# A change to a kernel

A Trainium2 kernel in raw Bass. Each change is traced through the code before it is run; then its result is given, and at the end why.

## The inputs

From the reference program:

~~~python
D_MODEL = 1024
BATCH = 1
SEQ = 2048
DEPTH = 1
HEAD_DIM = 64
N_HEADS_A = 8
N_HEADS_B = 8
WIDTH_A = N_HEADS_A * HEAD_DIM
WIDTH_B = N_HEADS_B * HEAD_DIM
MIX_WIDTH = WIDTH_A + WIDTH_B
IN_SIZES = (WIDTH_A, WIDTH_A, WIDTH_A, WIDTH_B, WIDTH_B, WIDTH_B, MIX_WIDTH)
IN_COLS = sum(IN_SIZES)
DILATED_CONFIGS = ((128, 1), (512, 4), (2048, 16))
BLK = 128
N_BUCKETS = 32
MAX_DISTANCE = 2048
LN_EPS = 1e-5
DEEPNORM_ALPHA = (2.0 * DEPTH) ** 0.25
DEEPNORM_BETA = (8.0 * DEPTH) ** -0.25
kernel_name = "hybrid_dilated_stickbreaking_deepnorm"
_drawn_inputs = setup_inputs
def setup_inputs(seed: int = 0) -> dict:
    key = jax.random.key(seed)
    ks = jax.random.split(key, 10)
    x = jax.random.normal(ks[0], (BATCH, SEQ, D_MODEL), jnp.float32)
    ln0_g = 1.0 + 0.02 * jax.random.normal(ks[1], (D_MODEL,), jnp.float32)
    ln0_b = 0.02 * jax.random.normal(ks[2], (D_MODEL,), jnp.float32)
    col_scale = np.ones((IN_COLS,), np.float32)
    offs = np.concatenate([[0], np.cumsum(IN_SIZES)])
    col_scale[offs[2]:offs[3]] = DEEPNORM_BETA
    col_scale[offs[5]:offs[6]] = DEEPNORM_BETA
    w_in = (jax.random.normal(ks[3], (DEPTH, D_MODEL, IN_COLS), jnp.float32)
            * (D_MODEL ** -0.5) * jnp.asarray(col_scale))
    w_out = (jax.random.normal(ks[4], (DEPTH, MIX_WIDTH, D_MODEL), jnp.float32)
             * (MIX_WIDTH ** -0.5) * DEEPNORM_BETA)
    b_out = 0.02 * jax.random.normal(ks[5], (DEPTH, D_MODEL), jnp.float32)
    ln_g = 1.0 + 0.02 * jax.random.normal(ks[6], (DEPTH, D_MODEL), jnp.float32)
    ln_b = 0.02 * jax.random.normal(ks[7], (DEPTH, D_MODEL), jnp.float32)
    rel_bias = 0.5 * jax.random.normal(ks[8], (N_BUCKETS, N_HEADS_A), jnp.float32)
    return {"x": x, "ln0_g": ln0_g, "ln0_b": ln0_b, "w_in": w_in, "w_out": w_out,
            "b_out": b_out, "ln_g": ln_g, "ln_b": ln_b, "rel_bias": rel_bias}
def setup_inputs(seed=0):
    import zlib
    import numpy as np
    out = dict(_drawn_inputs(seed))
    spreads = {}
    factors = {'ln0_b': 2.73, 'b_out': 3.228, 'ln_g': 2.74, 'ln_b': 2.868, 'rel_bias': 8.0}
    for name, (base, spread) in spreads.items():
        noise = np.random.default_rng([zlib.crc32(name.encode()), seed]).standard_normal(out[name].shape)
        drawn = base * np.exp(spread * noise) if base else spread * noise
        out[name] = __import__('jax').numpy.asarray(drawn.astype(out[name].dtype))
    for name, factor in factors.items():
        out[name] = (out[name] * factor).astype(out[name].dtype)
    return out
~~~

## The kernel

This version passes the check below. Parts that the changes do not touch are left out, as marked.

~~~python
from contextlib import ExitStack
import numpy as np
import concourse.bass as bass
from concourse import mybir
F32 = mybir.dt.float32
F32R = mybir.dt.float32r
ALU = mybir.AluOpType
ACT = mybir.ActivationFunctionType
T = 2048
D = 1024
DH = 64
HEADS = 8
WIDTH = HEADS * DH
IN_COLS = 6 * WIDTH + 2 * WIDTH
GATE_COL = 6 * WIDTH
P = 128
KD = D // P
TB = T // P
CH = 512
NCH = T // CH
QB = CH // P
DILATIONS = (1, 4, 16)
# ... lines 23 to 25 left out
TOE = 3 * P
# ... lines 27 to 29 left out
SCALE = DH ** -0.5
ROW = DH + 2
def at(it, per_turn, n):
    return it * per_turn + n
def bucket_onehot():
    oh = np.zeros((N_BUCKETS + 1, 3, TOE), np.float32)
    max_exact = N_BUCKETS // 2
    for c, dil in enumerate(DILATIONS):
        for u in range(TOE):
            delta = 2 * P - 1 - u
            if 0 <= delta <= BAND:
# ... lines 41 to 43 left out
                else:
                    n = np.float32(dist)
                    b = max_exact + int(np.float32(np.log(n / np.float32(max_exact))
                                                   / np.log(MAX_DISTANCE / max_exact)
                                                   * (N_BUCKETS - max_exact)))
                    b = min(b, N_BUCKETS - 1)
                oh[b, c, u] = 1.0
            else:
# ... lines 52 to 58 stand in the diff
def stick_mask():
    m = np.zeros((P, CH), np.float32)
# ... lines 61 to 63 left out
class Memory:
    def __init__(self, nc, stack):
        self.nc, self.stack = nc, stack
    def sb(self, name, shape, dtype=F32):
        return self.stack.enter_context(self.nc.sbuf_tensor(name, shape, dtype))
    def ps(self, name, shape=(P, CH)):
        return self.stack.enter_context(self.nc.psum_tensor(name, list(shape), F32))
    def ring(self, name, n, shape, dtype=F32):
        return [self.sb(f"{name}{i}", shape, dtype) for i in range(n)]
    def banks(self, name, n):
        return [self.ps(f"{name}{i}") for i in range(n)]
    def sems(self, name, n):
        return [self.sem(f"{name}{i}") for i in range(n)]
    def sem(self, name):
        return self.stack.enter_context(self.nc.semaphore(name))
def norm_phase(nc, x, ln_g, ln_b, rel_bias, onehot, xhat_d, toe_d, ident, h_hi, h_lo):
    GROUPS = 2
    TILES = 4 * GROUPS
# ... lines 82 to 226 left out
SEGMENTS = (("qk", 0, 0, 8), ("qk", 3 * WIDTH, 2 * WIDTH, 8), ("gate", GATE_COL, 0, 8),
# ... lines 228 to 230 left out
    before = 0
    for kind, _, row, tiles in SEGMENTS:
        yield kind, row, tiles // 2, before
        before += tiles
def projection_phase(nc, w_tiles, qk_hi_d, qk_lo_d, gate_d, va_d, vb_d, ident, h_hi, h_lo):
    TILES = 2
    STEPS = TILES * NCH
    V_TILES = 24
    with ExitStack() as stack:
# ... lines 240 to 371 left out
        def _(dve):
# ... lines 373 to 389 left out
            for kind, row, turns, before in segments():
                base = before * NCH
                def turn(it):
                    for s in range(STEPS):
                        j, ch = divmod(s, NCH)
                        cols = slice(ch * CH, (ch + 1) * CH)
                        step = base + at(it, STEPS, s + 1)
                        if ch == 0:
                            dve.wait_ge(lo_stored[j], 16 * before + at(it, 32, 32))
                        if kind == "qk":
                            dve.wait_ge(first_done, step)
                            dve.tensor_tensor(st_lo[j][:, cols], acc[s % 4][:],
                                              st_hi[j][:, cols].bitcast(F32),
                                              ALU.subtract).then_inc(second_done, 1)
                        elif kind == "gate":
                            dve.wait_ge(first_done, step)
                            dve.tensor_tensor(st_lo[j][:, cols].bitcast(F32), acc[s % 4][:],
                                              st_hi[j][:, cols].bitcast(F32),
                                              ALU.mult).then_inc(second_done, 1)
                        else:
                            dve.wait_ge(proj_done, 2 * NCH + step)
                            dve.wait_ge(vtp_done, step - V_TILES * NCH)
# ... lines 412 to 419 left out
                    for it in range(turns):
                        turn(it)
# ... lines 422 to 428 stand in the diff
    STEPS = len(UNITS) * QB
    GROUPS = TURN_HEADS * NCH
    W_SLOTS = 16
    TRANSPOSE_LAG, HIGH_LAG, LOW_LAG, VALUES_LAG = 7, 8, 8, 11
# ... lines 433 to 447 stand in the diff
        WT_hi = m.ring("WT_hi", 4, [P, CH], F32R)
        WT_lo = m.ring("WT_lo", 4, [P, CH], F32R)
# ... lines 450 to 468 stand in the diff
        def first_block(j, g, c):
            return j if c == g else 0
        def turn_index(u):
            return u * QB
        def group_index(par, g):
# ... lines 474 to 497 stand in the diff
                sp.dma_start(y_d[bass.ds(at(it, TURN_HEADS, par) * DH + WIDTH, DH), g * CH:(g + 1) * CH],
# ... lines 499 to 536 stand in the diff
                                   ALU.mult).then_inc(y_done, 1)
            with pool.Fori(0, TURNS) as it:
                differences(it, 0)
                apply_gate(it, 0, 0)
                differences(it, 1)
                for g in range(1, NCH):
                    apply_gate(it, 0, g)
                for g in range(NCH):
                    apply_gate(it, 1, g)
        @block.tensor
# ... lines 547 to 559 stand in the diff
                k = slice(c * CH, c * CH + width)
                pe.matmul(z_ps[n % 2][:, 0:width], q_hi2[par][:, q], k_both[par][:, k],
                          start=True, stop=False)
                pe.matmul(z_ps[n % 2][:, 0:width], q_lo0[par][:, q], k_both[par][:, k],
                          start=False, stop=True).then_inc(z_done, 1)
            def transpose_block(it, u, j):
# ... lines 566 to 570 left out
                for i in range(first_block(j, g, c), QB):
                    last = pe.transpose(t_ps[n % 4][:, i * P:(i + 1) * P],
                                        W[(turn_index(u) + i) % W_SLOTS][:, j * P:(j + 1) * P], ident[:])
                last.then_inc(t_done, 1)
            def values(it, u, j):
                par, g, c = UNITS[u]
                n = turn_index(u) + j
# ... lines 578 to 583 stand in the diff
                cols = slice(first_block(j, g, c) * P, CH)
                pe.wait_ge(lo_done, 4 + at(it, STEPS, n + 1))
                last = (c, j) == (0, QB - 1)
                pe.matmul(o[:, cols], dv[par][:, c * QB + j, :], WT_hi[n % 4][:, cols],
                          start=False, stop=False)
                pe.matmul(o[:, cols], dv[par][:, c * QB + j, :], WT_lo[n % 4][:, cols],
                          start=False, stop=last).then_inc(av_done, 1)
# ... lines 591 to 598 left out
        @block.scalar
# ... lines 600 to 607 stand in the diff
                width = keys(i, g, c)
# ... lines 609 to 612 left out
            def high_part(it, u, j):
                par, g, c = UNITS[u]
                n = turn_index(u) + j
                cols = slice(first_block(j, g, c) * P, CH)
                act.wait_ge(t_done, W_SLOTS + at(it, STEPS, n + 1))
                act.wait_ge(av_done, at(it, STEPS, n + 1))
                act.activation(WT_hi[n % 4][:, cols], t_ps[n % 4][:, cols], ACT.Copy).then_inc(hi_done, 1)
            def copy_low(it, u):
# ... lines 621 to 624 left out
                act.activation(o_low[n % 2][:], o_ps[g % 2][DH:P, :], ACT.Copy).then_inc(low_copied, 1)
# ... lines 626 to 635 left out
        def _(dve):
# ... lines 637 to 643 stand in the diff
                width = keys(i, g, c)
# ... lines 645 to 653 left out
                dve.tensor_tensor_scan(W[n % W_SLOTS][:, 0:width][:, ::-1], w[n % 4][:, 0:width][:, ::-1],
                                       above[:, ::-1], first, ALU.mult, ALU.max).then_inc(scan_done, 1)
            def low_part(it, u, j):
                par, g, c = UNITS[u]
                n = turn_index(u) + j
                cols = slice(first_block(j, g, c) * P, CH)
                dve.wait_ge(hi_done, at(it, STEPS, n + 1))
                dve.wait_ge(av_done, at(it, STEPS, n + 1))
                dve.tensor_tensor(WT_lo[n % 4][:, cols], t_ps[n % 4][:, cols],
                                  WT_hi[n % 4][:, cols].bitcast(F32), ALU.subtract).then_inc(lo_done, 1)
            def add_halves(it, u):
                par, g, c = UNITS[u]
                n = group_index(par, g)
                dve.wait_ge(low_copied, 2 + at(it, GROUPS, n + 1))
# ... lines 668 to 680 stand in the diff
                        scan(it, s // QB, s % QB)
                    if 0 <= s - LOW_LAG < STEPS:
                        low_part(it, (s - LOW_LAG) // QB, (s - LOW_LAG) % QB)
# ... lines 684 to 699 stand in the diff
                for idx, r, n in tiles[a:a + size]:
                    nk = 1 if n == 0 else 2
                    bunch.append((c, idx, r, n, nk, col))
                    col += nk * P
                out.append((bunch, col))
        return out
    BUNCHES = make_bunches()
# ... lines 707 to 724 stand in the diff
        PT_lo = m.ring("PT_lo", PART_SLOTS, [P, CH], F32R)
        o_low = m.ring("oa_low", 2, [P, 4, DH])
        rows = m.ring("rows", 2, [P, 3, NTILE, ROW])
        moved = m.sb("moved", [P, 2, NTILE, ROW])
# ... lines 729 to 732 left out
        factor = m.sb("factor", [P, 3, NTILE])
        y_pos = m.sb("y_pos", [P, TB, P])
        term = m.sb("term", [P, TB, DH])
        gate = m.sb("gate_a", [P, T])
        y_out = m.ring("ya_out", 2, [P, CH])
# ... lines 738 to 746 stand in the diff
        rows_moved, rows_back = m.sem("rows_moved"), m.sem("rows_back")
        passed = m.sem("a_passed")
# ... lines 749 to 785 stand in the diff
                    sp.dma_start(y_d[bass.ds(pair * P, P), ch * CH:(ch + 1) * CH],
                                 y_out[ch % 2][:]).then_inc(y_stored[ch % 2], 16)
            def load_gate(pair):
# ... lines 789 to 800 stand in the diff
                    sp.dma_start(moved[:, c - 1, :, :],
                                 move_d[c - 1][par][:, :].rearrange("(n p) x -> p n x", p=P)) \
# ... lines 803 to 815 stand in the diff
                move(PAIRS - 1, par)
            finish(PAIRS - 1)
            for i in range(2):
# ... lines 819 to 832 stand in the diff
                    q0 = r + d * P * n
                    k0 = r + d * P * (n - nk + 1)
                    q = slice(q0, q0 + d * (P - 1) + 1, d)
                    k = slice(k0, k0 + d * (nk * P - 1) + 1, d)
                    out = s_ps[b % 2][:, col:col + nk * P]
                    pe.matmul(out, q_hi2[par][:, q], k_both[par][:, k], start=True, stop=False)
                    last = pe.matmul(out, q_lo0[par][:, q], k_both[par][:, k], start=False, stop=True)
                last.then_inc(s_done, 1)
            def transpose_weights(it, b):
# ... lines 842 to 844 left out
                for col in range(0, width, P):
                    last = pe.transpose(t_ps[b % 2][:, col:col + P], prob[b % SCORE_SLOTS][:, col:col + P], ident[:])
                last.then_inc(pt_done, 1)
            def values(it, b):
# ... lines 849 to 855 stand in the diff
                    for kb in range(nk):
                        w = slice(col + kb * P, col + (kb + 1) * P)
                        vk = v[c][par][:, idx - nk + 1 + kb, :]
# ... lines 859 to 867 stand in the diff
                                            y_pos[:, ch * 4 + j, :], ident[:])
                    last.then_inc(y_done, 1)
            def turn(it, pair_before):
                for s in range(STEPS + LAG_V):
# ... lines 872 to 877 left out
                    if s == PAIR_AT and pair_before is not None:
                        transpose_pair(pair_before)
# ... lines 880 to 886 stand in the diff
            act.sem_inc(low_copied, 2)
            def weights(it, b):
                par, bunch = b // NB, BUNCHES[b % NB][0]
                act.wait_ge(min_done, 2 + at(it, STEPS, b + 1))
                act.wait_ge(pt_done, at(it, STEPS, b + 1))
                for c, idx, r, n, nk, col in bunch:
                    last = act.activation(prob[b % SCORE_SLOTS][:, col:col + nk * P], neg_s[b % SCORE_SLOTS][:, col:col + nk * P],
                                          ACT.Exp, scale=-1.0, bias=rows[par][:, c, idx, DH:DH + 1],
                                          accum_out=rows[par][:, c, idx, DH + 1:DH + 2])
                last.then_inc(exp_done, 1)
            def high_part(it, b):
# ... lines 898 to 900 left out
                act.activation(PT_hi[b % PART_SLOTS][:, 0:width], t_ps[b % 2][:, 0:width], ACT.Copy).then_inc(hi_done, 1)
            def copy_low(it, par, bank, b):
                n = par * OBANKS + bank
                act.wait_ge(pv_done, PART_SLOTS + at(it, STEPS, b + 1))
                act.wait_ge(rows_done, at(it, 2 * OBANKS, n + 1))
                src = o_ps[n % 2][:].rearrange("p (i a d) -> p i a d", i=4, a=2)
                act.activation(o_low[n % 2][:], src[:, :, 1, :], ACT.Copy).then_inc(low_copied, 1)
# ... lines 908 to 927 left out
            exp_weights(PAIRS - 1, 1)
        @block.vector
        def _(dve):
            dve.sem_inc(min_done, 2)
# ... lines 932 to 939 stand in the diff
                    dve.wait_ge(bias_loaded[par], at(it, 48, 48))
                    if not (isinstance(it, int) and it == 0):
                        dve.wait_ge(merged, 1 + at(it, 2, par - 1))
# ... lines 943 to 945 left out
                for c, idx, r, n, nk, col in bunch:
                    last = dve.tensor_tensor_reduce(
# ... lines 948 to 950 left out
                last.then_inc(min_done, 1)
            def low_part(it, b):
# ... lines 953 to 955 left out
                dve.tensor_tensor(PT_lo[b % PART_SLOTS][:, 0:width], t_ps[b % 2][:, 0:width],
                                  PT_hi[b % PART_SLOTS][:, 0:width].bitcast(F32), ALU.subtract).then_inc(lo_done, 1)
            def add_halves(it, par, bank, b):
# ... lines 959 to 965 stand in the diff
                t = rows[par][:, 0, :, :] if c == 0 else moved[:, c - 1, :, :]
# ... lines 967 to 970 left out
            def weigh_maxima(it, par):
# ... lines 972 to 974 left out
                for c in range(3):
                    last = dve.tensor_tensor(diff[:, c, :], neg_m[:], stat(par, c, 0), ALU.subtract)
                last.then_inc(diff_done, 1)
            def weigh_sums(it, par):
                dve.wait_ge(exp_small, at(it, 2, par + 1))
                for c in range(3):
                    last = dve.tensor_tensor(den[:, c, :], weight[:, c, :], stat(par, c, 1), ALU.mult)
                step(last, it, par, 3)
                step(dve.tensor_tensor(neg_m[:], den[:, 0, :], den[:, 1, :], ALU.add), it, par, 4)
                step(dve.tensor_tensor(neg_m[:], neg_m[:], den[:, 2, :], ALU.add), it, par, 5)
                step(dve.reciprocal(den[:, 0, :], neg_m[:]), it, par, 6)
# ... lines 986 to 998 stand in the diff
                        minima(it, s)
# ... lines 1000 to 1007 left out
                    if s == WEIGH_AT and before is not None:
                        weigh_maxima(before, 1)
                    if s == WEIGH_AT + 1 + NB:
                        weigh_sums(it, 0)
# ... lines 1012 to 1024 stand in the diff
                h = at(it, 2, par)
                pool.wait_ge(weigh_done, h + 1)
                if par == 0:
                    pool.wait_ge(y_done, at(it, NCH, NCH))
                out = y_pos[:, :, par * DH:(par + 1) * DH]
                for c in range(3):
                    src = rows[par][:, 0, :, 0:DH] if c == 0 else moved[:, c - 1, :, 0:DH]
                    share = factor[:, c, :].unsqueeze(2).broadcast_to([P, TB, DH])
                    if c == 0:
                        pool.tensor_tensor(out, src, share, ALU.mult).then_inc(pool_step, 1)
                    else:
                        pool.tensor_tensor(term[:], src, share, ALU.mult).then_inc(pool_step, 1)
                        pool.wait_ge(pool_step, h * 4 + 2 * c)
                        last = pool.tensor_tensor(out, out, term[:], ALU.add)
                        if c == 1:
                            last.then_inc(pool_step, 1)
                            pool.wait_ge(pool_step, h * 4 + 3)
# ... lines 1042 to 1050 stand in the diff
    HALVES = D // CH
    STEPS = TURN_TILES * HALVES
    with ExitStack() as stack:
        m = Memory(nc, stack)
# ... lines 1055 to 1072 left out
        wo_loaded, tile_loaded = m.sems("wo_loaded", 2), m.sems("tile_loaded", 2)
        rows_loaded, rows_ready = m.sem("rows_loaded"), m.sem("rows_ready")
        wo_hi_done, wo_split = m.sem("wo_hi_done"), m.sem("wo_split")
        y_hi_done, y_split = m.sem("y_hi_done"), m.sem("y_split")
        base_step, base_done = m.sem("base_step"), m.sem("base_done")
        mm_done, sum_done, stats_done, mv_done = (m.sem("out_mm_done"), m.sem("u_done"),
                                                  m.sem("stats4_done"), m.sem("mv4_done"))
        var_done, rstd_done, norm_step, res_done = (m.sem("var4_done"), m.sem("rstd4_done"),
# ... lines 1081 to 1173 left out
        def _(dve):
# ... lines 1175 to 1208 left out
            def split_wo(k):
# ... lines 1210 to 1212 left out
                dve.tensor_tensor(wo_lo[:, k, :], wo_raw[k % 2][:], wo_hi[:, k, :].bitcast(F32),
                                  ALU.subtract).then_inc(wo_split, 1)
# ... lines 1215 to 1228 left out
def build(nc, x, ln0_g, ln0_b, w_tiles, w_out, b_out, ln_g, ln_b, rel_bias, onehot, selector, mask, out):
    xhat_d = nc.dram_tensor("xhat_d", [T, D], F32)
    toe_d = nc.dram_tensor("toe_d", [3, HEADS, P, TOE], F32)
    qk_hi_d = nc.dram_tensor("qk_hi_d", [4 * WIDTH, T], F32)
    qk_lo_d = nc.dram_tensor("qk_lo_d", [4 * WIDTH, T], F32)
    gate_d = nc.dram_tensor("gate_d", [2 * WIDTH, T], F32)
    va_d = nc.dram_tensor("va_d", [HEADS, T, 2, DH], F32)
    vb_d = nc.dram_tensor("vb_d", [T + 1, WIDTH], F32)
    y_d = nc.dram_tensor("y_d", [2 * WIDTH, T], F32)
    with ExitStack() as stack:
        ident = stack.enter_context(nc.sbuf_tensor("ident", [P, P], F32))
        with ExitStack() as front:
            h_hi = front.enter_context(nc.sbuf_tensor("h_hi", [P, KD, T], F32R))
# ... lines 1242 to 1249 stand in the diff
    cols = [w[:, c:c + tiles * P] for _, c, _, tiles in SEGMENTS]
    w = np.concatenate(cols, axis=1).reshape(KD, P, W_TILES, P)
    return np.ascontiguousarray(np.asarray(x)[0]), np.ascontiguousarray(w.transpose(2, 1, 0, 3))
# ... lines 1253 to 1272 left out
~~~

## The check

Each version is built for the chip and then run in the instruction-level simulator with its race detector on. The run must end, and the outputs must be finite and agree with the reference within bounds. A version can fail by a data race, a semaphore race, a deadlock, NaN or inf, wrong values, a read of memory that it has not written, or a refusal by the build. The simulator fills memory that was never written with NaN and refuses most reads of bytes that still belong to an earlier tile. The race detector takes semaphore waits and drains, with what follows from them, as order. Queue order serves between TensorE's matmuls and transposes, except in the row-tile case below; on another engine it does not order a compute instruction's write after an earlier compute instruction's read, whatever the distance. It also counts as data races, when nothing orders them, two engines on one PSUM bank and 32-partition quadrant, reads included; two matmuls from different row tiles of one tiling mode into one bank and quadrant; and two Pool instructions in which different Q7 cores both read or both write the same 16 partitions, the cores being counted from each operand's start partition. A wait on an engine's compute instruction covers its earlier compute instructions. Most reads of SBUF or PSUM bytes last written under another tensor's name are refused, padding included.

## Change 1, to the kernel above

~~~diff
--- before.py
+++ after.py
@@ -52,7 +52,7 @@
                 oh[N_BUCKETS, c, u] = 1.0
     return oh.reshape(N_BUCKETS + 1, 3 * TOE)
 def block_selector():
-    sel = np.zeros((P, T), np.float32)
+    sel = np.zeros((TB, T), np.float32)
     for b in range(TB):
         sel[b, b * P:(b + 1) * P] = 1.0
     return sel
@@ -422,7 +422,28 @@
                 else:
                     with dve.Fori(0, turns) as it:
                         turn(it)
-def stick_phase(nc, qk_hi_d, qk_lo_d, gate_d, vb_d, selector, mask, ident, y_d):
+class HeadTiles:
+    QK_LOADS = 5
+    def __init__(self, nc, stack):
+        m = Memory(nc, stack)
+        self.k_both = m.ring("k_both", 2, [P, T], F32R)
+        self.q_hi2 = m.ring("q_hi2", 2, [P, T], F32R)
+        self.q_lo0 = m.ring("q_lo0", 2, [P, T], F32R)
+        self.bias = m.ring("bias", 2, [P, 3, 2 * P])
+        self.qk_loaded, self.bias_loaded = m.sems("a_qk_loaded", 2), m.sems("bias_loaded", 2)
+    def qk_pieces(self, qk_hi_d, qk_lo_d, q, k, par, cols=slice(0, T)):
+        parts = ((self.k_both, 0, qk_hi_d, k), (self.k_both, DH, qk_lo_d, k),
+                 (self.q_hi2, 0, qk_hi_d, q), (self.q_hi2, DH, qk_hi_d, q), (self.q_lo0, 0, qk_lo_d, q))
+        return [(tile[par][half:half + DH, cols].bitcast(F32), src[bass.ds(row, DH), cols])
+                for tile, half, src, row in parts]
+    def load_dilated(self, sp, qk_hi_d, qk_lo_d, toe_d, head, par):
+        for dst, src in self.qk_pieces(qk_hi_d, qk_lo_d, head * DH, head * DH + WIDTH, par):
+            sp.dma_start(dst, src).then_inc(self.qk_loaded[par], 16)
+        for c in range(3):
+            flat = toe_d[c, bass.ds(head, 1), :, :].rearrange("o a b -> o (a b)")
+            band = flat[:, P - 1:P - 1 + P * (TOE - 1)].rearrange("o (i u) -> (o i) u", u=TOE - 1)
+            sp.dma_start(self.bias[par][:, c, :], band[:, 0:2 * P]).then_inc(self.bias_loaded[par], 16)
+def stick_phase(nc, heads, qk_hi_d, qk_lo_d, gate_d, vb_d, toe_d, selector, mask, ident, y_d):
     TURN_HEADS = 2
     TURNS = HEADS // TURN_HEADS
     UNITS = [(par, g, c) for par in range(TURN_HEADS) for g in range(NCH) for c in range(g, -1, -1)]
@@ -433,15 +454,13 @@
     Q_ROW, K_ROW = 2 * WIDTH, 3 * WIDTH
     with ExitStack() as stack:
         m = Memory(nc, stack)
-        k_both = m.ring("k_both", 2, [P, T], F32R)
-        q_hi2 = m.ring("q_hi2", 2, [P, T], F32R)
-        q_lo0 = m.ring("q_lo0", 2, [P, T], F32R)
+        k_both, q_hi2, q_lo0 = heads.k_both, heads.q_hi2, heads.q_lo0
         v_cur = m.ring("v_cur", 2, [P, TB, DH])
         v_prev = m.ring("v_prev", 2, [P, TB, DH])
         v_diff = m.sb("v_diff", [P, TB, DH])
         dv = m.ring("dv", 2, [P, TB, 2 * DH], F32R)
         v_end = m.ring("v_end", 2, [TB, DH])
-        v_end2 = m.ring("v_end2", 2, [P, 2 * DH], F32R)
+        v_end2 = m.ring("v_end2", 2, [TB, 2 * DH], F32R)
         gate = m.ring("gate", 2, [DH, T])
         w = m.ring("w", 4, [P, CH])
         W = m.ring("W", W_SLOTS, [P, CH])
@@ -450,19 +469,23 @@
         o_low = m.ring("o_low", 2, [DH, CH])
         y_sum = m.ring("y_sum", 2, [DH, CH])
         y_out = m.ring("y_out", 2, [DH, CH])
-        sel_f = m.sb("sel_f", [P, T])
-        sel = m.sb("sel", [P, T], F32R)
+        sel_f = m.sb("sel_f", [TB, T])
+        sel = m.sb("sel", [TB, T], F32R)
+        zeros = m.sb("zeros", [P, CH])
         ones_above = m.sb("ones_above", [P, CH])
         z_ps, t_ps, o_ps = m.banks("z_ps", 2), m.banks("wt_ps", 4), m.banks("o_ps", 2)
-        loaded, y_stored = m.sems("b_loaded", 2), m.sems("b_y_stored", 2)
-        const_loaded, zeros_set, sel_done = m.sem("b_const_loaded"), m.sem("b_zeros_set"), m.sem("sel_done")
+        first_loaded, v_loaded, rest_loaded = (m.sems("b_first_loaded", 2), m.sems("b_v_loaded", 2),
+                                               m.sems("b_rest_loaded", 2))
+        y_stored = m.sems("b_y_stored", 2)
+        sel_loaded, mask_loaded, sel_done = m.sem("sel_loaded"), m.sem("mask_loaded"), m.sem("sel_done")
+        zeros_set, pool_zeros_set = m.sem("b_zeros_set"), m.sem("b_pool_zeros_set")
         pool_passed = m.sem("b_pool_passed")
         dv_step, dv_done = m.sem("dv_step"), m.sem("dv_done")
         z_done, w_done, scan_done = m.sem("z_done"), m.sem("w_done"), m.sem("scan_done")
         t_done, hi_done, lo_done = m.sem("wt_done"), m.sem("wt_hi_done"), m.sem("wt_lo_done")
         av_done, low_copied, sum_done, y_done = (m.sem("b_av_done"), m.sem("o_low_copied"),
                                                  m.sem("y_sum_done"), m.sem("b_y_done"))
-        LOADS = 10
+        QK, V, REST = HeadTiles.QK_LOADS, 3, HeadTiles.QK_LOADS + 1
         block = stack.enter_context(nc.Block())
         def keys(i, g, c):
             return P * (i + 1) if c == g else CH
@@ -474,24 +497,22 @@
             return par * NCH + g
         @block.sync
         def _(sp):
-            sp.dma_start(sel_f[:], selector).then_inc(const_loaded, 16)
-            sp.dma_start(ones_above[:], mask).then_inc(const_loaded, 16)
-            def load(head, par):
-                q, k = head * DH + Q_ROW, head * DH + K_ROW
-                pieces = [(k_both[par][0:DH, :].bitcast(F32), qk_hi_d[bass.ds(k, DH), :]),
-                          (k_both[par][DH:P, :].bitcast(F32), qk_lo_d[bass.ds(k, DH), :]),
-                          (q_hi2[par][0:DH, :].bitcast(F32), qk_hi_d[bass.ds(q, DH), :]),
-                          (q_hi2[par][DH:P, :].bitcast(F32), qk_hi_d[bass.ds(q, DH), :]),
-                          (q_lo0[par][0:DH, :].bitcast(F32), qk_lo_d[bass.ds(q, DH), :]),
-                          (v_cur[par][:], vb_d[1:T + 1, bass.ds(head * DH, DH)]
-                           .rearrange("(b p) d -> p b d", p=P)),
-                          (v_prev[par][:], vb_d[0:T, bass.ds(head * DH, DH)]
-                           .rearrange("(b p) d -> p b d", p=P)),
-                          (v_end[par][:], vb_d[P:T + 1:P, bass.ds(head * DH, DH)]),
-                          (gate[par][:], gate_d[bass.ds(head * DH + WIDTH, DH), :])]
-                assert len(pieces) == LOADS - 1
+            def load_first(head, par):
+                for dst, src in heads.qk_pieces(qk_hi_d, qk_lo_d, head * DH + Q_ROW, head * DH + K_ROW,
+                                                par, slice(0, CH)):
+                    sp.dma_start(dst, src).then_inc(first_loaded[par], 16)
+            def load_rest(head, par):
+                for dst, src in ((v_cur[par][:], vb_d[1:T + 1, bass.ds(head * DH, DH)]
+                                  .rearrange("(b p) d -> p b d", p=P)),
+                                 (v_prev[par][:], vb_d[0:T, bass.ds(head * DH, DH)]
+                                  .rearrange("(b p) d -> p b d", p=P)),
+                                 (v_end[par][:], vb_d[P:T + 1:P, bass.ds(head * DH, DH)])):
+                    sp.dma_start(dst, src).then_inc(v_loaded[par], 16)
+                pieces = heads.qk_pieces(qk_hi_d, qk_lo_d, head * DH + Q_ROW, head * DH + K_ROW, par,
+                                         slice(CH, T))
+                pieces.append((gate[par][:], gate_d[bass.ds(head * DH + WIDTH, DH), :]))
                 for dst, src in pieces:
-                    sp.dma_start(dst, src).then_inc(loaded[par], 16)
+                    sp.dma_start(dst, src).then_inc(rest_loaded[par], 16)
             def store(it, par, g):
                 n = group_index(par, g)
                 sp.wait_ge(y_done, 2 + at(it, GROUPS, n + 1))
@@ -499,38 +520,50 @@
                              y_out[n % 2][:]).then_inc(y_stored[n % 2], 16)
             sp.sem_inc(y_stored[0], 16)
             sp.sem_inc(y_stored[1], 16)
-            for par in range(TURN_HEADS):
-                load(par, par)
+            load_first(0, 0)
+            sp.dma_start(ones_above[:], mask).then_inc(mask_loaded, 16)
+            sp.dma_start(sel_f[:], selector).then_inc(sel_loaded, 16)
+            load_rest(0, 0)
+            load_first(1, 1)
+            load_rest(1, 1)
             with sp.Fori(0, TURNS - 1) as it:
                 for par in range(TURN_HEADS):
                     for g in range(NCH):
                         store(it, par, g)
-                    load(at(it, TURN_HEADS, TURN_HEADS + par), par)
+                    load_first(at(it, TURN_HEADS, TURN_HEADS + par), par)
+                    load_rest(at(it, TURN_HEADS, TURN_HEADS + par), par)
             for par in range(TURN_HEADS):
                 for g in range(NCH):
                     store(TURNS - 1, par, g)
+                if par == 0:
+                    heads.load_dilated(sp, qk_hi_d, qk_lo_d, toe_d, 0, 0)
             for par in range(2):
                 sp.wait_ge(y_stored[par], 16 + 16 * TURNS * GROUPS // 2)
         @block.gpsimd
         def _(pool):
             pool.sem_inc(y_done, 2)
-            pool.wait_ge(zeros_set, 5)
+            pool.memset(zeros[:], 0.0).then_inc(pool_zeros_set, 1)
+            pool.wait_ge(pool_zeros_set, 1)
+            pool.memset(q_lo0[1][DH:P, :].bitcast(F32), 0.0).then_inc(pool_zeros_set, 1)
+            pool.wait_ge(pool_zeros_set, 2)
             def differences(it, par):
-                pool.wait_ge(loaded[par], at(it, 16 * (LOADS - 1), 16 * (LOADS - 1)))
+                pool.wait_ge(v_loaded[par], at(it, 16 * V, 16 * V))
                 n = at(it, 2 * 4, 4 * par)
                 pool.tensor_tensor(v_diff[:], v_prev[par][:], v_cur[par][:], ALU.subtract).then_inc(dv_step, 1)
-                pool.tensor_copy(v_end2[par][0:TB, 0:DH], v_end[par][:]).then_inc(dv_step, 1)
+                pool.tensor_copy(v_end2[par][:, 0:DH], v_end[par][:]).then_inc(dv_step, 1)
                 pool.wait_ge(dv_step, n + 2)
                 pool.sem_inc(pool_passed, 1)
                 pool.tensor_copy(dv[par][:, :, 0:DH], v_diff[:]).then_inc(dv_step, 1)
-                pool.tensor_tensor(v_end2[par][0:TB, DH:2 * DH], v_end[par][:],
-                                   v_end2[par][0:TB, 0:DH].bitcast(F32), ALU.subtract).then_inc(dv_step, 1)
+                pool.tensor_tensor(v_end2[par][:, DH:2 * DH], v_end[par][:],
+                                   v_end2[par][:, 0:DH].bitcast(F32), ALU.subtract).then_inc(dv_step, 1)
                 pool.wait_ge(dv_step, n + 4)
                 pool.tensor_tensor(dv[par][:, :, DH:2 * DH], v_diff[:],
                                    dv[par][:, :, 0:DH].bitcast(F32), ALU.subtract).then_inc(dv_done, 1)
                 pool.wait_ge(dv_done, at(it, 2, par + 1))
             def apply_gate(it, par, g):
                 n = group_index(par, g)
+                if g == 0:
+                    pool.wait_ge(rest_loaded[par], at(it, 16 * REST, 16 * REST))
                 pool.wait_ge(sum_done, 2 + at(it, GROUPS, n + 1))
                 pool.wait_ge(y_stored[n % 2], at(it, 16 * GROUPS // 2, 16 * (n // 2 + 1)))
                 pool.tensor_tensor(y_out[n % 2][:], y_sum[n % 2][:], gate[par][:, g * CH:(g + 1) * CH],
@@ -547,13 +580,15 @@
         def _(pe):
             pe.sem_inc(t_done, W_SLOTS)
             pe.sem_inc(av_done, 4)
-            pe.wait_ge(zeros_set, 5)
-            pe.wait_ge(sel_done, 1)
+            pe.wait_ge(zeros_set, 1)
+            pe.wait_ge(pool_zeros_set, 2)
             def scores(it, u, i):
                 par, g, c = UNITS[u]
                 n = turn_index(u) + i
                 if (g, c, i) == (0, 0, 0):
-                    pe.wait_ge(loaded[par], at(it, 16 * (LOADS - 1), 16 * (LOADS - 1)))
+                    pe.wait_ge(first_loaded[par], at(it, 16 * QK, 16 * QK))
+                if (g, c, i) == (1, 1, 0):
+                    pe.wait_ge(rest_loaded[par], at(it, 16 * REST, 16 * REST))
                 pe.wait_ge(w_done, at(it, STEPS, n + 1))
                 width = keys(i, g, c)
                 q = slice(g * CH + i * P, g * CH + (i + 1) * P)
@@ -578,6 +613,7 @@
                 o = o_ps[g % 2]
                 if (c, j) == (g, 0):
                     if g == 0:
+                        pe.wait_ge(sel_done, 1)
                         pe.wait_ge(dv_done, at(it, 2, par + 1))
                     pe.wait_ge(sum_done, at(it, GROUPS, group_index(par, g) + 1))
                     pe.matmul(o[:], v_end2[par][:], sel[:, g * CH:(g + 1) * CH], start=True, stop=False)
@@ -600,8 +636,6 @@
         def _(act):
             act.sem_inc(w_done, 2)
             act.sem_inc(low_copied, 2)
-            act.wait_ge(const_loaded, 32)
-            act.activation(sel[:], sel_f[:], ACT.Copy).then_inc(sel_done, 1)
             def survive(it, u, i):
                 par, g, c = UNITS[u]
                 n = turn_index(u) + i
@@ -637,7 +671,6 @@
             dve.sem_inc(scan_done, 4)
             dve.sem_inc(lo_done, 4)
             dve.sem_inc(sum_done, 2)
-            dve.wait_ge(const_loaded, 32)
             def scan(it, u, i):
                 par, g, c = UNITS[u]
                 n = turn_index(u) + i
@@ -668,13 +701,11 @@
                 dve.wait_ge(y_done, at(it, GROUPS, n + 1))
                 dve.tensor_tensor(y_sum[n % 2][:], o_ps[g % 2][0:DH, :], o_low[n % 2][:],
                                   ALU.add).then_inc(sum_done, 1)
-            zeros = sel_f
-            for par in range(2):
-                dve.memset(q_lo0[par][DH:P, :].bitcast(F32), 0.0).then_inc(zeros_set, 1)
-                dve.memset(v_end2[par][:].bitcast(F32), 0.0).then_inc(zeros_set, 1)
-            dve.wait_ge(sel_done, 1)
-            dve.memset(zeros[:, 0:CH], 0.0).then_inc(zeros_set, 1)
-            dve.wait_ge(zeros_set, 5)
+            dve.memset(q_lo0[0][DH:P, :].bitcast(F32), 0.0).then_inc(zeros_set, 1)
+            dve.wait_ge(sel_loaded, 16)
+            dve.tensor_copy(sel[:], sel_f[:]).then_inc(sel_done, 1)
+            dve.wait_ge(mask_loaded, 16)
+            dve.wait_ge(pool_zeros_set, 1)
             with dve.Fori(0, TURNS) as it:
                 for s in range(STEPS + VALUES_LAG + 2):
                     if s < STEPS:
@@ -684,16 +715,17 @@
                     u, i = divmod(s - VALUES_LAG - 1, QB)
                     if u >= 0 and i == QB - 1 and UNITS[u][2] == 0:
                         add_halves(it, u)
-def dilated_phase(nc, qk_hi_d, qk_lo_d, gate_d, va_d, toe_d, ident, y_d):
+def dilated_phase(nc, heads, qk_hi_d, qk_lo_d, gate_d, va_d, toe_d, ident, y_d):
     TURN_HEADS = 2
     PAIRS = HEADS // TURN_HEADS
     NTILE = TB
+    ORDER = (2, 1, 0)
     def tiles_of(c):
         per = TB // DILATIONS[c]
         return [(r * per + n, r, n) for r in range(DILATIONS[c]) for n in range(per)]
     def make_bunches():
         out = []
-        for c in range(3):
+        for c in ORDER:
             tiles, size = tiles_of(c), (4 if c == 2 else 2)
             for a in range(0, NTILE, size):
                 col, bunch = 0, []
@@ -707,18 +739,17 @@
     NB = len(BUNCHES)
     STEPS = TURN_HEADS * NB
     OBANKS = 3 * NTILE // 4
+    def bank_of(c, idx):
+        return ORDER.index(c) * (NTILE // 4) + idx // 4
     LAG_T, LAG_H, LAG_L, LAG_V, LAG_O = 2, 2, 2, 3, 4
-    WEIGH_AT, PAIR_AT = 5, 14
+    WEIGH_AT, PAIR_AT = 2, 11
     SCORE_SLOTS, PART_SLOTS = 4, 4
     BANKS_AFTER = [[bank for bank in range(OBANKS)
-                    if (bank // 4, bank % 4 * 4 + 3) in [t[:2] for t in bunch]] for bunch, _ in BUNCHES]
+                    if bank in [bank_of(t[0], t[1]) for t in bunch if t[1] % 4 == 3]] for bunch, _ in BUNCHES]
     with ExitStack() as stack:
         m = Memory(nc, stack)
-        k_both = m.ring("ka_both", 2, [P, T], F32R)
-        q_hi2 = m.ring("qa_hi2", 2, [P, T], F32R)
-        q_lo0 = m.ring("qa_lo0", 2, [P, T], F32R)
+        k_both, q_hi2, q_lo0, bias = heads.k_both, heads.q_hi2, heads.q_lo0, heads.bias
         v = [m.ring(f"va{c}_", 2, [P, TB, 2 * DH], F32R) for c in range(3)]
-        bias = m.ring("bias", 2, [P, 3, 2 * P])
         neg_s = m.ring("neg_s", SCORE_SLOTS, [P, CH])
         prob = m.ring("prob", SCORE_SLOTS, [P, CH])
         PT_hi = m.ring("PT_hi", PART_SLOTS, [P, CH], F32R)
@@ -738,9 +769,9 @@
         s_ps, t_ps = m.banks("s_ps", 2), m.banks("pt_ps", 2)
         o_ps, y_ps = m.banks("oa_ps", 2), m.banks("y_ps", 2)
         move_d = [[nc.dram_tensor(f"move{c}{i}_d", [T, ROW], F32) for i in range(2)] for c in (1, 2)]
-        loaded, bias_loaded = m.sems("a_loaded", 2), m.sems("bias_loaded", 2)
+        qk_loaded, bias_loaded = heads.qk_loaded, heads.bias_loaded
+        v_loaded = [m.sems(f"va{c}_loaded", 2) for c in range(3)]
         gate_loaded = m.sem("gate_a_loaded")
-        zeros_set = m.sem("a_zeros_set")
         s_done, min_done, exp_done = m.sem("s_done"), m.sem("min_done"), m.sem("exp_done")
         pt_done, hi_done, lo_done = m.sem("pt_done"), m.sem("pt_hi_done"), m.sem("pt_lo_done")
         pv_done, low_copied, rows_done = m.sem("pv_done"), m.sem("oa_low_copied"), m.sem("rows_done")
@@ -749,37 +780,29 @@
         small, diff_done, weigh_done = m.sem("small_step"), m.sem("diff_done"), m.sem("weigh_done")
         exp_small = m.sem("exp_small")
         pool_step, merged = m.sem("pool_step"), m.sem("merged")
+        last_step, last_merged = m.sem("last_step"), m.sem("last_merged")
         y_done, gated = m.sem("y_transposed"), m.sem("gated")
         y_stored = m.sems("a_y_stored", 2)
-        LOADS = 13
+        V_LOADS = (2, 4, 2)
         MOVES = 5
         SMALL = 6
         block = stack.enter_context(nc.Block())
         @block.sync
         def _(sp):
-            def load(head, par):
-                q, k = head * DH, head * DH + WIDTH
-                pieces = [(k_both[par][0:DH, :].bitcast(F32), qk_hi_d[bass.ds(k, DH), :]),
-                          (k_both[par][DH:P, :].bitcast(F32), qk_lo_d[bass.ds(k, DH), :]),
-                          (q_hi2[par][0:DH, :].bitcast(F32), qk_hi_d[bass.ds(q, DH), :]),
-                          (q_hi2[par][DH:P, :].bitcast(F32), qk_hi_d[bass.ds(q, DH), :]),
-                          (q_lo0[par][0:DH, :].bitcast(F32), qk_lo_d[bass.ds(q, DH), :])]
+            def load_values(head, par):
                 src = va_d[bass.ds(head, 1), :, :, :].rearrange("o t a d -> (o t) (a d)")
+                for r in (0, 8):
+                    sp.dma_start(v[2][par][:, r:r + 8, :].bitcast(F32),
+                                 src.rearrange("(p r) x -> p r x", r=16)[:, r:r + 8, :]) \
+                        .then_inc(v_loaded[2][par], 16)
+                for r in range(4):
+                    sp.dma_start(v[1][par][:, 4 * r:4 * r + 4, :].bitcast(F32),
+                                 src.rearrange("(n p r) x -> r p n x", p=P, r=4)[r]) \
+                        .then_inc(v_loaded[1][par], 16)
                 for p in (0, DH):
-                    pieces.append((v[0][par][p:p + DH].bitcast(F32),
-                                   src.rearrange("(n p) x -> p n x", p=P)[p:p + DH]))
-                for r in range(4):
-                    pieces.append((v[1][par][:, 4 * r:4 * r + 4, :].bitcast(F32),
-                                   src.rearrange("(n p r) x -> r p n x", p=P, r=4)[r]))
-                for r in (0, 8):
-                    pieces.append((v[2][par][:, r:r + 8, :].bitcast(F32),
-                                   src.rearrange("(p r) x -> p r x", r=16)[:, r:r + 8, :]))
-                for dst, piece in pieces:
-                    sp.dma_start(dst, piece).then_inc(loaded[par], 16)
-                for c in range(3):
-                    flat = toe_d[c, bass.ds(head, 1), :, :].rearrange("o a b -> o (a b)")
-                    band = flat[:, P - 1:P - 1 + P * (TOE - 1)].rearrange("o (i u) -> (o i) u", u=TOE - 1)
-                    sp.dma_start(bias[par][:, c, :], band[:, 0:2 * P]).then_inc(bias_loaded[par], 16)
+                    sp.dma_start(v[0][par][p:p + DH].bitcast(F32),
+                                 src.rearrange("(n p) x -> p n x", p=P)[p:p + DH]) \
+                        .then_inc(v_loaded[0][par], 16)
             def finish(pair):
                 for ch in range(NCH):
                     sp.wait_ge(gated, 2 + at(pair, NCH, ch + 1))
@@ -789,12 +812,13 @@
                 sp.dma_start(gate[:], gate_d[bass.ds(pair * P, P), :]).then_inc(gate_loaded, 16)
             def move(it, par):
                 h = at(it, 2, par)
-                sp.wait_ge(rows_done, 2 + at(it, 2 * OBANKS, (par + 1) * OBANKS))
+                sp.wait_ge(rows_done, 2 + at(it, 2 * OBANKS, par * OBANKS + bank_of(2, NTILE - 1) + 1))
+                sp.dma_start(move_d[1][par][:, :].rearrange("(p r) x -> p r x", r=DILATIONS[2]),
+                             rows[par][:, 2, :, :]).then_inc(rows_moved, 16)
+                sp.wait_ge(rows_done, 2 + at(it, 2 * OBANKS, par * OBANKS + bank_of(1, NTILE - 1) + 1))
                 out = move_d[0][par][:, :].rearrange("(n p r) x -> r p n x", p=P, r=DILATIONS[1])
                 for r in range(DILATIONS[1]):
                     sp.dma_start(out[r], rows[par][:, 1, 4 * r:4 * r + 4, :]).then_inc(rows_moved, 16)
-                sp.dma_start(move_d[1][par][:, :].rearrange("(p r) x -> p r x", r=DILATIONS[2]),
-                             rows[par][:, 2, :, :]).then_inc(rows_moved, 16)
                 sp.wait_ge(merged, h + 1)
                 sp.wait_ge(rows_moved, h * (16 * MOVES) + 16 * MOVES)
                 for c in (1, 2):
@@ -803,13 +827,16 @@
                         .then_inc(rows_back, 16)
             sp.sem_inc(y_stored[0], 16)
             sp.sem_inc(y_stored[1], 16)
-            load(0, 0)
-            load(1, 1)
+            load_values(0, 0)
+            heads.load_dilated(sp, qk_hi_d, qk_lo_d, toe_d, 1, 1)
+            load_values(1, 1)
             load_gate(0)
             with sp.Fori(0, PAIRS - 1) as it:
                 for par in range(2):
                     move(it, par)
-                    load(at(it, 2, 2 + par), par)
+                    sp.wait_ge(rows_done, 2 + at(it, 2 * OBANKS, (par + 1) * OBANKS))
+                    heads.load_dilated(sp, qk_hi_d, qk_lo_d, toe_d, at(it, 2, 2 + par), par)
+                    load_values(at(it, 2, 2 + par), par)
                 finish(it)
                 load_gate(at(it, 1, 1))
             for par in range(2):
@@ -819,14 +846,13 @@
                 sp.wait_ge(y_stored[i], 16 + 16 * PAIRS * NCH // 2)
         @block.tensor
         def _(pe):
-            pe.wait_ge(zeros_set, 2)
             pe.sem_inc(pt_done, SCORE_SLOTS)
             pe.sem_inc(pv_done, PART_SLOTS)
             pe.sem_inc(y_done, NCH)
             def scores(it, b):
                 par, bunch = b // NB, BUNCHES[b % NB][0]
                 if b % NB == 0:
-                    pe.wait_ge(loaded[par], at(it, 16 * LOADS, 16 * LOADS))
+                    pe.wait_ge(qk_loaded[par], at(it, 16 * HeadTiles.QK_LOADS, 16 * HeadTiles.QK_LOADS))
                 pe.wait_ge(min_done, at(it, STEPS, b + 1))
                 for c, idx, r, n, nk, col in bunch:
                     d = DILATIONS[c]
@@ -849,7 +875,9 @@
                 par, bunch = b // NB, BUNCHES[b % NB][0]
                 pe.wait_ge(lo_done, 2 + at(it, STEPS, b + 1))
                 for c, idx, r, n, nk, col in bunch:
-                    bank = par * OBANKS + c * 4 + idx // 4
+                    bank = par * OBANKS + bank_of(c, idx)
+                    if idx == 0:
+                        pe.wait_ge(v_loaded[c][par], at(it, 16 * V_LOADS[c], 16 * V_LOADS[c]))
                     if idx % 4 == 0:
                         pe.wait_ge(rows_done, at(it, 2 * OBANKS, bank + 1))
                     out = o_ps[bank % 2][:, (idx % 4) * P:(idx % 4 + 1) * P]
@@ -859,9 +887,11 @@
                         pe.matmul(out, PT_hi[b % PART_SLOTS][:, w], vk, start=(kb == 0), stop=False)
                         last = pe.matmul(out, PT_lo[b % PART_SLOTS][:, w], vk, start=False, stop=(kb == nk - 1))
                 last.then_inc(pv_done, 1)
-            def transpose_pair(pair):
-                pe.wait_ge(merged, 1 + at(pair, 2, 2))
+            def transpose_pair(pair, last_pair=False):
+                pe.wait_ge(merged, 1 + at(pair, 2, 1 if last_pair else 2))
                 for ch in range(NCH):
+                    if last_pair:
+                        pe.wait_ge(last_merged, ch + 1)
                     pe.wait_ge(gated, at(pair, NCH, ch + 1))
                     for j in range(4):
                         last = pe.transpose(y_ps[ch % 2][:, j * P:(j + 1) * P],
@@ -880,7 +910,7 @@
             turn(0, None)
             with pe.Fori(1, PAIRS) as it:
                 turn(it, it - 1)
-            transpose_pair(PAIRS - 1)
+            transpose_pair(PAIRS - 1, last_pair=True)
         @block.scalar
         def _(act):
             act.sem_inc(exp_done, SCORE_SLOTS)
@@ -932,8 +962,6 @@
             dve.sem_inc(lo_done, 2)
             dve.sem_inc(rows_done, 2)
             dve.sem_inc(gated, 2)
-            for par in range(2):
-                dve.memset(q_lo0[par][DH:P, :].bitcast(F32), 0.0).then_inc(zeros_set, 1)
             def minima(it, b):
                 par, bunch = b // NB, BUNCHES[b % NB][0]
                 if b % NB == 0:
@@ -959,7 +987,7 @@
                 n = par * OBANKS + bank
                 dve.wait_ge(low_copied, 2 + at(it, 2 * OBANKS, n + 1))
                 src = o_ps[n % 2][:].rearrange("p (i a d) -> p i a d", i=4, a=2)
-                c, quad = divmod(bank, 4)
+                c, quad = ORDER[bank // 4], bank % 4
                 dve.tensor_tensor(rows[par][:, c, 4 * quad:4 * quad + 4, 0:DH], src[:, :, 0, :],
                                   o_low[n % 2][:], ALU.add).then_inc(rows_done, 1)
             def stat(par, c, k):
@@ -986,13 +1014,31 @@
                 dve.wait_ge(merged, at(it, 2, par + 1))
                 dve.tensor_tensor(factor[:], weight[:], den[:, 0, :].unsqueeze(1).broadcast_to([P, 3, NTILE]),
                                   ALU.mult).then_inc(weigh_done, 1)
-            def apply_gate(pair):
-                dve.wait_ge(gate_loaded, at(pair, 16, 16))
-                for ch in range(NCH):
-                    dve.wait_ge(y_done, NCH + at(pair, NCH, ch + 1))
-                    dve.wait_ge(y_stored[ch % 2], at(pair, 16 * NCH // 2, 16 * (ch // 2 + 1)))
-                    dve.tensor_tensor(y_out[ch % 2][:], y_ps[ch % 2][:], gate[:, ch * CH:(ch + 1) * CH],
-                                      ALU.mult).then_inc(gated, 1)
+            def apply_gate(pair, ch):
+                if ch == 0:
+                    dve.wait_ge(gate_loaded, at(pair, 16, 16))
+                dve.wait_ge(y_done, NCH + at(pair, NCH, ch + 1))
+                dve.wait_ge(y_stored[ch % 2], at(pair, 16 * NCH // 2, 16 * (ch // 2 + 1)))
+                dve.tensor_tensor(y_out[ch % 2][:], y_ps[ch % 2][:], gate[:, ch * CH:(ch + 1) * CH],
+                                  ALU.mult).then_inc(gated, 1)
+            def merge_last(ch):
+                tiles = slice(4 * ch, 4 * ch + 4)
+                out, part = y_pos[:, tiles, DH:P], term[:, tiles, :]
+                if ch == 0:
+                    dve.wait_ge(merged, 2 * PAIRS)
+                    dve.wait_ge(weigh_done, 2 * PAIRS)
+                for c in range(3):
+                    src = rows[1][:, 0, tiles, 0:DH] if c == 0 else moved[:, c - 1, tiles, 0:DH]
+                    share = factor[:, c, tiles].unsqueeze(2).broadcast_to([P, 4, DH])
+                    dve.tensor_tensor(out if c == 0 else part, src, share, ALU.mult).then_inc(last_step, 1)
+                    if c > 0:
+                        dve.wait_ge(last_step, 4 * ch + 2 * c)
+                        last = dve.tensor_tensor(out, out, part, ALU.add)
+                        if c == 1:
+                            last.then_inc(last_step, 1)
+                            dve.wait_ge(last_step, 4 * ch + 3)
+                        else:
+                            last.then_inc(last_merged, 1)
             def turn(it, before):
                 for s in range(STEPS + LAG_O + 1):
                     if s < STEPS:
@@ -1012,13 +1058,18 @@
                     if s == WEIGH_AT + 1 and before is not None:
                         weigh_sums(before, 1)
                     if s == PAIR_AT and before is not None:
-                        apply_gate(before)
+                        for ch in range(NCH):
+                            apply_gate(before, ch)
             turn(0, None)
             with dve.Fori(1, PAIRS) as it:
                 turn(it, it - 1)
             weigh_maxima(PAIRS - 1, 1)
             weigh_sums(PAIRS - 1, 1)
-            apply_gate(PAIRS - 1)
+            for ch in range(NCH):
+                merge_last(ch)
+                if ch > 0:
+                    apply_gate(PAIRS - 1, ch - 1)
+            apply_gate(PAIRS - 1, NCH - 1)
         @block.gpsimd
         def _(pool):
             def merge(it, par):
@@ -1042,9 +1093,10 @@
                         else:
                             last.then_inc(merged, 1)
             pool.sem_inc(merged, 1)
-            with pool.Fori(0, PAIRS) as it:
+            with pool.Fori(0, PAIRS - 1) as it:
                 merge(it, 0)
                 merge(it, 1)
+            merge(PAIRS - 1, 0)
 def output_phase(nc, xhat_d, y_d, w_out, ln0_g, ln0_b, b_out, ln_g, ln_b, out):
     TURN_TILES = 2
     TURNS = TB // TURN_TILES
@@ -1242,8 +1294,10 @@
             h_lo = front.enter_context(nc.sbuf_tensor("h_lo", [P, KD, T], F32R))
             norm_phase(nc, x, ln0_g, ln0_b, rel_bias, onehot, xhat_d, toe_d, ident, h_hi, h_lo)
             projection_phase(nc, w_tiles, qk_hi_d, qk_lo_d, gate_d, va_d, vb_d, ident, h_hi, h_lo)
-        stick_phase(nc, qk_hi_d, qk_lo_d, gate_d, vb_d, selector, mask, ident, y_d)
-        dilated_phase(nc, qk_hi_d, qk_lo_d, gate_d, va_d, toe_d, ident, y_d)
+        with ExitStack() as mixers:
+            heads = HeadTiles(nc, mixers)
+            stick_phase(nc, heads, qk_hi_d, qk_lo_d, gate_d, vb_d, toe_d, selector, mask, ident, y_d)
+            dilated_phase(nc, heads, qk_hi_d, qk_lo_d, gate_d, va_d, toe_d, ident, y_d)
         output_phase(nc, xhat_d, y_d, w_out, ln0_g, ln0_b, b_out, ln_g, ln_b, out)
 def lay_out(x, w_in):
     w = np.asarray(w_in)[0]
~~~

### Trace

1. Hunks in order.
- `block_selector` returns `[TB, T]`.
- `HeadTiles` holds `k_both`, `q_hi2`, `q_lo0`, `bias`, `qk_loaded` and `bias_loaded` for both phases.
- Stick tiles: `v_end2`, `sel_f` and `sel` shrink to 16 partitions; `zeros` gets its own tile; `loaded` splits into `first_loaded`, `v_loaded` and `rest_loaded`, and `const_loaded` into `sel_loaded` and `mask_loaded`.
- Stick SP: column-split loads, and `load_dilated(…, 0, 0)` in the last turn.
- Stick Pool, PE, ACT and DVE: memsets shared between Pool and DVE, the `sel` copy on DVE, new waits.
- Dilated: `ORDER = (2, 1, 0)`, `bank_of`, `WEIGH_AT` 2, `PAIR_AT` 11, shared tiles, per-dilation `v_loaded`, an earlier `move`, `merge_last` on DVE.
- `build` wraps both phases in `mixers`.

2. Space in the stick phase, KiB per partition. `k_both`, `q_hi2`, `q_lo0` take 48; `v_cur`, `v_prev`, `v_diff` 20; `dv` 16; `v_end`, `v_end2` 1.5; `gate` 16; `w` 8; `W` 32; `WT_hi`, `WT_lo` 16; `o_low`, `y_sum`, `y_out` 12; `sel_f`, `sel` 16; `zeros`, `ones_above` 4; `bias` 6; `ident` 0.5. The sum is 196 against about 208. The dilated phase only moves tiles it already had.

3. Do the split loads cover each read? The first part is 5 DMAs on columns 0 to 511, waited as `16 * QK` = 80 at unit (0,0). Group 0 reads only those columns. UNITS then gives (1,1), where `rest_loaded` is waited at 96: five pieces plus `gate`. The order g=1, c=1 comes before c=0, so columns from 512 are first read behind that wait. Pool waits `v_loaded` at 48 for three DMAs, and `rest_loaded` before its first `gate` read. Reloads follow `store(it, par, 3)`, whose `y_done` comes after `sum_done` and `av_done`, which cover the PE reads, and after Pool's own reads.

4. Initial writes. Pool memsets `zeros` from partition 0, then `q_lo0[1][DH:P]` from partition 64. Core 0 of the second and core 4 of the first both write partitions 64 to 79; the Trainium skill says consecutive Pool instructions do not order different cores. `pool.wait_ge(pool_zeros_set, 1)` stands between them, and a wait for 2 follows. PE waits `zeros_set` 1 and `pool_zeros_set` 2 before any score; DVE waits `pool_zeros_set` 1, `mask_loaded` and `sel_loaded`. Removing the `v_end2` memset leaves no unwritten rows, because all 16 are written by `differences`.

5. Is the 16-row matmul legal and ordered? `v_end2` is `[16, 128]` and `sel` is `[16, 512]` per group; both start at partition 0 and the output is one whole bank. It opens the group with `start=True`, and the 128-row matmuls after it accumulate. They also start at row 0 and span the whole array, so they are not another row tile of the same mode. The contraction is unchanged, since the dropped rows were zero. `sel_done` is waited first, and the DVE copy writes F32R.

6. The early `load_dilated` overwrites `k_both[0]`, `q_hi2[0]` and `q_lo0[0][0:64]` during par 1 of the last turn. SP has just waited `y_done` for par 0, group 3 of turn 3, so the PE has finished with slot 0. The zero half keeps its bytes and its tensor name into the dilated phase. PE there waits `qk_loaded[0]` 80, DVE `bias_loaded[0]` 48. Slot 1 is loaded by the dilated SP. Each slot gets four loads, matching four turns.

7. Reordered bunches: c=2 gives 4 bunches, c=1 gives 8, c=0 gives 8, so NB is 20. Banks 0 to 3 are c=2, 4 to 7 c=1, 8 to 11 c=0, always rising. `ORDER[bank // 4]` inverts `bank_of`. PE's `rows_done >= bank + 1` frees the bank two earlier. Values wait 32, 64 and 32 per dilation at `idx == 0`, matching 2, 4 and 2 DMAs.

8. `move` now needs `rows_done` 2+4, then 2+8 for head 0. Does the weaker wait expose c=0? SP sends only c=1 and c=2. `weigh_maxima(it, 0)`, by `WEIGH_AT + NB`, falls at s=22 and reads c=0 minima from b=19. Its own lines are partly left out, but `low_part(20)` in the same step waits `hi_done`, which follows `pt_done`, `exp_done` and `min_done` of b=20; that covers b=19. The ACT sums are covered by `exp_small`.

9. Pool then reads `rows[0][:, 0, :, 0:DH]` behind `weigh_done`, set in `weigh_sums` at s=23. The last c=0 bank ends with b=19. With `LAG_O` 4 its `add_halves` is issued at s=23, in the lines just before the weighing; those lines are left out. The loop bound `STEPS + LAG_O + 1` would also fit a lag of 5, but the stick loop carries the same spare trip beyond its printed lag. At lag 4 the add precedes `weigh_done`, with no slack left. SP reloads slot 0 only after `rows_done` of all 12 banks.

10. Deadlock around s=2 and s=11. DVE at s=2 waits for `move(before, 1)`, which needs head (before, 0) merged; its weighing was at s=23 of the previous turn. SP waits in `finish(before)` for gating at s=11, then serves `move(it, 0)`, needed at s=22. PE at s=11 issues its pair transposes last in the step; they wait for the merge that follows the DVE weighing at s=3. No cycle appears.

11. `merge_last`: `merged` reaches 1 + 7 = 8, exactly `2 * PAIRS`; `weigh_done` reaches 8, which also covers DVE's own `rows` and `factor` writes. Pool's last use of `term` and the PE reads of old `y_pos` are behind `merged`, because `merge(3, 0)` waited `y_done` 16. For ch=0 `last_step` goes 1, 2 (wait 2), 3 (wait 3), 4 (wait 4); for ch=3 it ends at 16 with waits 14, 15, 16. PE waits `merged` 8 and `last_merged` ch+1. Its ch=2 transposes need `gated` 15, that is 2+12+1, given by `apply_gate(3, 0)` after merge 1. SP's last `move` needs `merged` 8, also reached.

12. Weighing: nothing printed fails. The riskiest new access is Pool's read of the last c=0 bank at `WEIGH_AT` 2, closed by `weigh_sums` raising `weigh_done` after the add, with the add's step unseen; next is the 16-row matmul. A race in the merge would be the likeliest fault. The forecast is a pass.

Verdict before the run: it passes the check (chance of passing: 78 in 100).

### Result

The version passed the check.

## Why change 1 passed

A near version failed with a data race:

~~~text
RaceCondition: Serialization hazard (Pool instruction with Q7 core 4 writing SBUF partitions 64-79 then Pool instruction with Q7 core 0 writing SBUF partitions 64-79): the earlier instruction is Pool instruction #45 and engine Pool is only synchronized with Pool instructions through #44 when the current instruction issues; two Q7 cores both reading, or both writing, the same 16 SBUF partitions at the same time can corrupt data and hang the Pool engine (seen on trn2 hardware). Make the Pool engine wait for the earlier instruction's completion before it issues the current one.
Earlier instruction:
[cut]
~~~

From that version to this one:

~~~diff
--- before.py
+++ after.py
@@ -544,5 +544,7 @@
             pool.sem_inc(y_done, 2)
             pool.memset(zeros[:], 0.0).then_inc(pool_zeros_set, 1)
+            pool.wait_ge(pool_zeros_set, 1)
             pool.memset(q_lo0[1][DH:P, :].bitcast(F32), 0.0).then_inc(pool_zeros_set, 1)
+            pool.wait_ge(pool_zeros_set, 2)
             def differences(it, par):
                 pool.wait_ge(v_loaded[par], at(it, 16 * V, 16 * V))
~~~

The riskiest place is Pool's start in the stick phase. `pool.memset(zeros[:], 0.0)` starts at partition 0, so core 4 writes partitions 64 to 79. The next memset, on `q_lo0[1][DH:P, :]`, starts at partition 64, so its core 0 writes the same 64 to 79. The tiles differ; the shared partitions alone make the hazard. `pool.wait_ge(pool_zeros_set, 1)` holds back the second until the first has completed.

The near version lacks this wait and `pool.wait_ge(pool_zeros_set, 2)`. Its message reports core 4, then core 0, writing 64-79, with Pool synchronized only through #44 when #45 is the earlier instruction. It names no tiles in its printed part, but the core order fits this pair, so #45 is likely the `zeros` memset.

The second wait plays the same part before the first `v_diff` instruction, which starts at partition 0 and whose core 4 writes 64 to 79; the `v_loaded` wait is on DMAs and does not cover the memset. Removing that wait alone: not run.

The deciding rule, two cores both writing the same 16 partitions, comes from the message. The GPSIMD page adds that consecutive Pool instructions are no barrier between cores.

The trace in hindsight. The forecast was right. Step 4 decided it: it found the overlap of core 4 and core 0 on partitions 64 to 79 and the wait between, which the near version's message confirms.

Steps 8 and 9 rested on left-out lines: where `weigh_maxima(it, 0)` stands, the waits of `low_part`, and the trip that issues `add_halves`. The pass settles for the simulator that Pool's read of the last c=0 bank is ordered at `WEIGH_AT` 2, and that the 16-row matmul is accepted. It shows neither the slack left there nor anything about the chip.

To carry over. When memsets move to Pool as neighbours with different start partitions, count the Q7 cores from each operand's start and look for a completion wait between any two instructions whose different cores write the same 16 partitions, even in different tiles.
